# Hybrid state-space and forgetting-attention layer with gated merge, projection and LayerNorm

A Trainium2 kernel in Tile, and a series of changes to it. Each change is traced through the code, then its result is given.

Dense projections run as three TensorE matmuls per 128-row slice on operands split into high and low `F32R` parts, while a `Flow` generator interleaves the work of the previous head group or pair. In the attention part, `pair` follows a timed `plan`: for each query block j of 256 queries it stores negated scores in `S[j, e]`, folds their minimum, takes `Exp`, multiplies with the values, and collects row sums in `rsum`. `norms` turns all 64 columns of `rsum` into reciprocals, and `normed` scales `gs` with them. Buffers rotate by tag: `st6` has two slots, while `fold`, `turn`, `sfold` and `rsum` have one each. Semaphores are generated from the recorded reads and writes, and a slot passes on only when every access to its earlier tile, wherever it stands in the code, has ended.

## The inputs

The reference program's inputs, by name, type and shape:

~~~text
x_prompt: float32 [1, 1024, 1024]
x_sample: float32 [8, 16, 1024]
cache_k: float32 [1, 8, 1024, 16, 64]
cache_v: float32 [1, 8, 1024, 16, 64]
cache_logf: float32 [1, 8, 1024, 16]
state_ssm: float32 [1, 8, 32, 64, 128]
state_conv: float32 [1, 8, 3, 4096]
w_in: float32 [1, 1024, 12336]
conv_w: float32 [1, 4, 4096]
conv_b: float32 [1, 4096]
dt_bias: float32 [1, 32]
a_log: float32 [1, 32]
d_skip: float32 [1, 32]
mnorm_w: float32 [1, 2048]
b_f: float32 [1, 16]
b_merge: float32 [1, 2048]
w_br_m: float32 [1, 2048, 1024]
w_br_a: float32 [1, 1024, 1024]
w_out: float32 [1, 1024, 1024]
ln_g: float32 [1, 1024]
ln_b: float32 [1, 1024]
~~~

## The kernel

This version passes the check below. Parts that the changes do not touch are left out, as marked.

~~~python
from contextlib import ExitStack
import numpy as np
import concourse.bacc as bacc
import concourse.bass as bass
import concourse.tile as tile
from concourse import mybir
from concourse._compat import with_exitstack
from concourse.bass_utils import run_bass_kernel_spmd
F32 = mybir.dt.float32
F32R = mybir.dt.float32r
BF16 = mybir.dt.bfloat16
AF = mybir.ActivationFunctionType
ALU = mybir.AluOpType
PSUM = bass.MemoryType.PSUM
DRAM = bass.MemoryType.DRAM
P = 128
D = 1024
KT = 8
SEQ = 1024
NB = 8
NS = 8
T = SEQ + P
CW = 384
NCH = 3
PAD = 3
SW = 19
EPS = 1e-5
DN_ALPHA = 2.0 ** 0.25
BIG = 1.0e30
QSCALE = -0.125
GATES_SSD = 6
GATES_FOX = 4
Z0, XS0, B0, C0, DT0 = 0, 2048, 4096, 5120, 6144
Q0, K0, V0, F0, G0, MM0, MA0 = 6176, 7200, 8224, 9248, 9264, 10288, 11312
GROUP_ORDER = ("z0", "x0", "x1", "z1", "b", "c")
def in_tiles():
    order = []
    for g in range(8):
        at = {"z0": Z0 + 256 * g, "z1": Z0 + 256 * g + 128, "x0": XS0 + 256 * g, "x1": XS0 + 256 * g + 128,
              "b": B0 + 128 * g, "c": C0 + 128 * g}
        order += [(at[n], 0.5 if n[0] == "z" else None) for n in GROUP_ORDER]
    gates = [(MM0 + 128 * j, 0.5) for j in range(8)] + [(MA0 + 128 * j, 0.5) for j in range(8)]
    order += gates[:GATES_SSD]
    for hp in range(8):
        order += [(V0 + 128 * hp, None), (G0 + 128 * hp, 0.5), (Q0 + 128 * hp, QSCALE), (K0 + 128 * hp, None)]
    return order + gates[GATES_SSD:]
def conv_order():
    return [ct for g in range(8) for ct in (2 * g, 2 * g + 1, 16 + g, 24 + g)]
CONST_COLS = {}
# ... lines 50 to 71 left out
def masks():
    i = np.arange(P)
    st, t = i // 16, i % 16
    b4, q = i // 32, i % 16
    out = []
    for half in range(2):
        out.append(~((st[None, :] == (4 * half + b4)[:, None]) & (t[None, :] <= q[:, None])))
    out += [np.ones((P, P), bool), i[:, None] > i[None, :], np.zeros((P, P), bool)]
    return np.ascontiguousarray(np.stack([np.where(m, BIG, 0.0) for m in out], 1).astype(np.float32))
class Flow:
    def __init__(self):
        self.gen, self.wait, self.later = None, 0.0, []
    def start(self, gen):
        self.drain()
        self.gen, self.wait = gen, 1.0
    def step(self):
        try:
            self.wait += next(self.gen)
        except StopIteration:
            self.gen = None
    def tick(self):
        for item in self.later[:]:
            item[0] -= 1
            if item[0] <= 0:
                self.later.remove(item)
                item[1]()
        self.wait -= 1.0
        while self.gen is not None and self.wait <= 0:
            self.step()
    def after(self, ticks, fn):
        self.later.append([ticks, fn])
    def drain(self):
        while self.gen is not None:
            self.step()
        while self.later:
            self.later.pop(0)[1]()
@with_exitstack
def trunk_step(ctx: ExitStack, tc: tile.TileContext, I, O):
    nc = tc.nc
    ve, ac, po, te, sy = nc.vector, nc.scalar, nc.gpsimd, nc.tensor, nc.sync
    dr = ctx.enter_context(tc.tile_pool(name="dr", bufs=1, space=DRAM))
    ps = ctx.enter_context(tc.tile_pool(name="ps", bufs=1, space=PSUM))
    cp = ctx.enter_context(tc.tile_pool(name="cp", bufs=1))
    wp = ctx.enter_context(tc.tile_pool(name="wp", bufs=2))
    flow = Flow()
    def pt(tag, name):
        return ps.tile([P, 512], F32, tag=tag, name=name, bufs=2)
    banks = ["d"]
    def bank(name):
        banks.append(banks.pop(0))
        return pt(banks[-1], name)
    def ch(c):
        return slice(c * CW, (c + 1) * CW)
    ym_d = dr.tile([16, P, T], F32, name="ym_d")
    ya_d = dr.tile([8, P, T], F32, name="ya_d")
    ss_d = dr.tile([8, T], F32, name="ss_d")
    rs_d = dr.tile([8, T], F32, name="rs_d")
    mn_d = dr.tile([8, 4, 2, 256], F32, name="mn_d")
    cs_d = dr.tile([P, SEQ + P], F32, name="cs_d")
    up_d = dr.tile([8, P, 768], F32, name="up_d")
    ac_d = dr.tile([32, T], F32, name="ac_d")
    rc_d = dr.tile([8, 4, 2, 256], F32, name="rc_d")
    gate_d = dr.tile([16, P, T], F32, name="gate_d")
    ident = cp.tile([P, P], F32, name="ident")
    ident_bf = cp.tile([P, P], BF16, name="ident_bf")
    ckt = cp.tile([P, 8, 16], F32, name="ckt")
    dcol = cp.tile([P, 16], F32, name="dcol")
    mcol = cp.tile([P, 16], F32, name="mcol")
    bcol = cp.tile([P, 16], F32, name="bcol")
    epst = cp.tile([P, 1], F32, name="epst")
# ... lines 142 to 146 left out
    def fetch():
        if todo:
            src, scale, cols = todo.pop(0)
            i = count[0]
            count[0] += 1
            raw = wp.tile([P, 1024], F32, tag="wr", name=f"wr{i}")
            with tc.high_priority(6000 if i > 1 else 0):
                sy.dma_start(raw[:, :cols], src)
            raws.append((i, raw, scale, cols))
    def split(more=True):
# ... lines 157 to 159 left out
        hi = wp.tile([P, 1024], F32R, tag="wh", name=f"wh{i}")
        lo = wp.tile([P, 1024], F32R, tag="wl", name=f"wl{i}")
# ... lines 162 to 172 left out
    def next_w():
        w = ready.pop(0)
        split()
        return w
    def passes(out, n, wcol, rhs):
        for k in range(n):
            wh, wl = wcol(k)
            xh, xl = rhs(k)
            te.matmul(out, wh, xh, start=(k == 0), stop=False)
            te.matmul(out, wh, xl, start=False, stop=False)
            te.matmul(out, wl, xh, start=False, stop=(k == n - 1))
            if k % 2:
                flow.tick()
    xp = ctx.enter_context(tc.tile_pool(name="xp", bufs=1))
    def x_slots(name):
        return [(xp.tile([P, KT, CW], F32R, tag=f"xhi{c}", name=f"{name}h{c}"),
                 xp.tile([P, KT, CW], F32R, tag=f"xlo{c}", name=f"{name}l{c}")) for c in range(NCH)]
    def dense(rhs, evac, m=P):
        hi, lo = next_w()
        for c in range(NCH):
            d = bank(f"d{count[0]}_{c}")[:m, :CW]
            passes(d, KT, lambda k: (hi[:, k * m:(k + 1) * m], lo[:, k * m:(k + 1) * m]),
                   lambda k: (rhs[c][0][:, k, :], rhs[c][1][:, k, :]))
            evac(c, d)
    X = x_slots("x")
    ssd_stack = ExitStack()
    s1 = ssd_stack.enter_context(tc.tile_pool(name="s1", bufs=1))
    nacum = s1.tile([P, 9, 32], F32, name="nacum")
    wdt = s1.tile([P, 9, 32], F32, name="wdt")
    dtm = s1.tile([P, 9, 32], F32, name="dtm")
    ea = s1.tile([P, 8, 32], F32, name="ea")
    eas = s1.tile([P, 8, 32], F32, name="eas")
    xac = s1.tile([P, 32], F32, name="xac")
    ones = s1.tile([P, 32], F32, name="ones")
    cw = s1.tile([P, 32, 4], F32, name="cw")
    cb = s1.tile([P, 32], F32, name="cb")
    ncol = I["const"].shape[1]
    cst = s1.tile([P, ncol], F32, name="cst")
    ceo = s1.tile([P, 2, 4, 2, 16], F32, name="ceo")
    def C(n):
        at, w = CONST_COLS[n]
        return cst[:, at:at + w]
    spa = ssd_stack.enter_context(tc.tile_pool(name="spa", bufs=1))
    lazy = {}
    pro_stack = ExitStack()
    pp = pro_stack.enter_context(tc.tile_pool(name="pp", bufs=1))
    dbf = pp.tile([48, 1], F32, name="dbf")
    sgn = pp.tile([48, 1], F32, name="sgn")
    alog = pp.tile([P, 32], F32, name="alog")
    dsk = pp.tile([P, 32], F32, name="dsk")
    clf = pp.tile([P, 8, P], F32, name="clf")
    sfx = pp.tile([P, SEQ + 1], F32, name="sfx")
    nsf = pp.tile([P, SEQ], F32, name="nsf")
    catm = pp.tile([P, 9, 48], F32, name="catm")
    dtf = pp.tile([48, T], F32, name="dtf")
    ff = pp.tile([16, P], F32, name="ff")
    pre = pp.tile([P, 8, 16], F32, name="pre")
    acf = pp.tile([32, T], F32, name="acf")
    cpro = pp.tile([P, I["const2"].shape[1]], F32, name="cpro")
    fones = pp.tile([P, P], F32, name="fones")
    def CP(n):
        at, w = CONST_COLS[n]
        return cpro[:, at:at + w]
# ... lines 236 to 239 left out
    for c in range(NCH):
        for h in range(4):
            k = slice(2 * h, 2 * h + 2)
            xr = pp.tile([P, 2, CW], F32, tag="xr", name=f"xr{c}_{h}", bufs=4)
# ... lines 244 to 259 left out
    def evac_dtf(c, d):
        ve.tensor_scalar(dtf[:, ch(c)], d, dbf[:, 0:1], sgn[:, 0:1], ALU.add, ALU.mult)
    dense(X, evac_dtf, m=48)
    def tables():
# ... lines 264 to 279 left out
        u, e, s, s2, pl = (pp.tile([P, W9], F32, name=n) for n in ("u", "e", "s", "s2", "pl"))
# ... lines 281 to 328 left out
        ma = pp.tile([P, 8, 32], F32, name="ma")
# ... lines 330 to 336 left out
        for b in range(1, 8):
            ve.tensor_tensor(pre[:, b, :], pre[:, b - 1, :], q3v[:, b - 1, 32:48], ALU.add)
        ve.tensor_tensor(ckt[:], ckt[:], pre[:], ALU.add)
        ac.activation(ea[:], q3v[:, :, 0:32], AF.Exp)
        yield 2
# ... lines 342 to 345 left out
        for c in range(NCH):
            d = pt("t", f"fm{c}")
            for j in range(3):
                b = 3 * c + j
                te.matmul(d[:48, j * P:(j + 1) * P], catm[:, b, :], C("tri") if b < 8 else C("bd"),
                          start=True, stop=True)
            ac.copy(acf[:, ch(c)], d[0:32, :CW])
# ... lines 353 to 359 left out
    def conv_dense(ct, name, sconv, nconv):
        out, raws_ = [], []
        def evac(c, d):
            raw = spa.tile([P, PAD + 256 + 8 * SW], F32, tag="raw", name=f"raw{name}_{c}", bufs=5)
            acc = spa.tile([P, CW], F32, tag="acc", name=f"acc{name}_{c}", bufs=16)
            n = CW if c < 2 else 256
            w3, bias = cw[:, ct, 3:4], cb[:, ct:ct + 1]
            if c == 0:
                po.memset(raw[:, 0:PAD], 0.0)
            else:
                po.tensor_copy(raw[:, 0:PAD], raws_[-1][:, CW:CW + PAD])
            ac.copy(raw[:, PAD:PAD + n], d[:, :n])
            ac.activation(acc[:], d, AF.Identity, bias=bias, scale=w3)
            parts = [(acc[:, :n], lambda j: raw[:, j:j + n])]
            if c == 2:
                sv = raw[:, PAD + 256:].rearrange("p (b w) -> p b w", w=SW)
                po.tensor_copy(sv[:, :, 0:3], sconv.rearrange("p (b w) -> p b w", w=3))
                ac.copy(sv[:, :, 3:], d[:, 256:].rearrange("p (b w) -> p b w", w=16))
                parts.append((acc[:, 256:].rearrange("p (b w) -> p b w", w=16), lambda j: sv[:, :, j:j + 16]))
                po.tensor_copy(nconv[:, 0:3], raw[:, 256:259])
                po.tensor_copy(nconv[:, 3:].rearrange("p (b w) -> p b w", w=3), sv[:, :, 16:])
            for a, src in parts:
                for j in range(3):
                    ve.scalar_tensor_tensor(a, src(j), cw[:, ct, j:j + 1], a, ALU.mult, ALU.add)
            ac.activation(raw[:, :CW], acc[:], AF.Tanh)
            ve.scalar_tensor_tensor(acc[:], raw[:, :CW], 1.0, acc[:], ALU.add, ALU.mult)
            raws_.append(raw)
            out.append(acc)
        dense(X, evac)
        return out
    def silu_dense(pool, tag, name, bufs, whole=None):
        out = []
        def evac(c, d):
            if whole is None:
                z = pool.tile([P, CW], F32, tag=tag, name=f"{name}_{c}", bufs=bufs)[:]
            else:
                z = whole[:, ch(c)]
            ac.activation(z, d, AF.Tanh)
            ve.scalar_tensor_tensor(z, z, 1.0, d, ALU.add, ALU.mult)
            out.append(z)
        dense(X, evac)
        return out
    def group_dense(g):
        sconv = spa.tile([P, 4, 24], F32, tag="sconv", name=f"sconv{g}", bufs=2)
        nconv = spa.tile([P, 4, 27], F32, tag="nconv", name=f"nconv{g}", bufs=2)
# ... lines 405 to 407 left out
        for n in GROUP_ORDER:
            if n[0] == "z":
                r[n] = silu_dense(spa, "z", f"z{g}{n}", 9)
            else:
                i, at = ct[n]
                r[n] = conv_dense(i, f"{g}{n}", sconv[:, at, :], nconv[:, at, :])
        sy.dma_start(O["conv"][g], nconv[:])
        return r
    def group(g, r):
        sp = lazy["spb"]
        xs, z, Bf, Cf = [r["x0"], r["x1"]], [r["z0"], r["z1"]], r["b"], r["c"]
        s0 = sp.tile([P, 8, 256], F32, tag="s0", name=f"s0_{g}", bufs=1)
        sy.dma_start(s0[:], I["state_ssm"][g])
        hs = slice(4 * g, 4 * g + 4)
        Y = 2.25
        st = {"S": None}
        xdt, wx, bt, Sb, mm, ces, yps, cbms = {}, {}, {}, {}, {}, {}, {}, {}
        sqs = sp.tile([P, 3, CW], F32, tag="sqs", name=f"sqs{g}", bufs=1)
        def transp(b):
# ... lines 427 to 431 left out
            xdt[b] = sp.tile([P, 4, 64], F32, tag="xdt", name=f"xdt{g}_{b}", bufs=4)
            wx[b] = sp.tile([P, 4, 64], F32, tag="wx", name=f"wx{g}_{b}", bufs=4)
            bt[b] = sp.tile([P, P], F32, tag="bt", name=f"bt{g}_{b}", bufs=3)
            ve.tensor_tensor(xdt[b][:], tp[:, :256].rearrange("p (h d) -> p h d", h=4),
                             dtm[:, b, hs][:, :, None].to_broadcast([P, 4, 64]), ALU.mult)
            po.tensor_tensor(wx[b][:], xdt[b][:], wdt[:, b, hs][:, :, None].to_broadcast([P, 4, 64]), ALU.mult)
            if b < 8:
                ac.copy(bt[b][:], tp[:, 256:384])
                return
            parts = sp.tile([P, 768], F32R, tag="parts", name=f"parts{g}", bufs=1)
# ... lines 442 to 445 left out
            ac.copy(wh, wv)
            po.tensor_tensor(wl, wv, wh.bitcast(F32), ALU.subtract)
            sy.dma_start(up_d[g], parts[:].bitcast(F32))
        def stack():
            stk = sp.tile([112, 4, 384], F32R, tag="stk", name=f"stk{g}", bufs=1)
            src = up_d[g].rearrange("(q i t) c -> i t q c", q=4, i=2)
            for i in range(2):
                for r, (b0, w0) in enumerate(((0, 256), (0, 512), (128, 256))):
                    rows_ = slice(64 * i + 16 * r, 64 * i + 16 * r + 16)
                    sy.dma_start(stk[rows_, :, 0:128].bitcast(F32), src[i][:, :, b0:b0 + 128])
                    sy.dma_start(stk[rows_, :, 128:384].bitcast(F32), src[i][:, :, w0:w0 + 256])
            return stk
        def cbt(c):
            cbp = pt("t", f"cb{g}_{c}")
            for j in range(3):
                js = slice(j * P, (j + 1) * P)
                te.matmul(cbp[:, js], Bf[c][:, js], Cf[c][:, js], start=True, stop=True)
            cbm = sp.tile([P, 3, P], F32, tag="cbm", name=f"cbm{g}_{c}", bufs=2)
            n = 3 if c < 2 else 2
            ve.tensor_tensor(cbm[:, :n, :], cbp[:, :n * P].rearrange("p (j l) -> p j l", j=n),
                             C("tri")[:, None, :].to_broadcast([P, n, P]), ALU.mult)
            if c == 2:
                ve.tensor_tensor(cbm[:, 2, :], cbp[:, 256:CW], C("bd"), ALU.mult)
            cbms[c] = cbm
        def states(c):
# ... lines 471 to 478 left out
            for b, dv in zip(blks, dS):
                Sb[b] = S = st["S"]
                Sn = sp.tile([P, 4, 64], F32, tag="S", name=f"S{g}_{b}", bufs=4)
                if S is None:
                    ac.copy(Sn[:], dv)
                else:
                    po.tensor_tensor(Sn[:], S[:], ea[:, b, hs][:, :, None].to_broadcast([P, 4, 64]), ALU.mult)
                    ve.tensor_tensor(Sn[:], Sn[:], dv, ALU.add)
                st["S"] = Sn
        def rows(c, i):
            for e in range(2):
                h = 4 * g + 2 * i + e
                ce = sp.tile([P, CW], F32, tag="ce", name=f"ce{c}_{h}", bufs=4)
                sy.dma_start(ce[:], ac_d[h:h + 1, ch(c)].to_broadcast([P, CW]))
                ces[c, 2 * i + e] = ce
        def decay(c, i):
            w = CW if c < 2 else 256
            for e in range(2):
                h = 4 * g + 2 * i + e
                m = sp.tile([P, 3, P], F32, tag="m", name=f"m{c}_{h}", bufs=4)
                ce = ces[c, 2 * i + e]
                for j in range(3):
                    b = 3 * c + j
                    ve.tensor_scalar(m[:, j, :], ce[:, j * P:(j + 1) * P], nacum[:, b, h:h + 1], 0.0,
                                     ALU.add, ALU.min)
                ac.activation(ce[:, :w], ce[:, :w], AF.Exp)
                ac.activation(m[:], m[:], AF.Exp)
                ve.tensor_tensor(m[:], m[:], cbms[c][:], ALU.mult)
                po.tensor_tensor(ce[:, :w], ce[:, :w], Cf[c][:, :w], ALU.mult)
                mm[c, 2 * i + e] = m
        def readout(c, i):
# ... lines 510 to 523 left out
            yt = sp.tile([P, CW], F32, tag="yt", name=f"yt{g}_{c}_{i}", bufs=2)
            ve.scalar_tensor_tensor(yt[:], xs[i][c][:], dcol[:, 2 * g + i:2 * g + i + 1], yp[:, :CW],
                                    ALU.mult, ALU.add)
            zc = z[i][c]
            po.tensor_tensor(zc, zc, yt[:], ALU.mult)
            sy.dma_start(ym_d[2 * g + i][:, ch(c)], zc)
            if i == 0:
                ac.activation(sqs[:, c, :], zc, AF.Square)
            else:
                ac.activation(yt[:], zc, AF.Square)
                po.tensor_tensor(sqs[:, c, :], sqs[:, c, :], yt[:], ALU.add)
        def sample_out():
            cv = Cf[2][:, 256:].rearrange("p (j i w) -> p j i w", j=4, i=2)
            for i in range(2):
                po.tensor_copy(ceo[:, i, :, i, :], cv[:, :, i, :])
            yo = pt("u", f"yo{g}")
            for i in range(2):
# ... lines 541 to 544 left out
            yos = sp.tile([P, 4, 64], F32, tag="yos", name=f"yos{g}", bufs=1)
# ... lines 546 to 548 left out
        def sample_decay(q):
            sv = s0[:].rearrange("p b (h d) -> p b h d", h=4)
            for bb in range(2 * q, 2 * q + 2):
                po.tensor_tensor(sv[:, bb], sv[:, bb],
                                 eas[:, bb, hs][:, :, None].to_broadcast([P, 4, 64]), ALU.mult)
        def sample_state(h, stk):
            sv = s0[:].rearrange("p (h q i) c -> p h i q c", h=2, i=2)
            for i in range(2):
                up = pt("u", f"up{g}_{h}_{i}")
                rows_ = slice(64 * i, 64 * i + 48)
                for q in range(2):
                    te.matmul(up[:, 256 * q:256 * q + 256], stk[rows_, 2 * h + q, 0:128],
                              stk[rows_, 2 * h + q, 128:384], start=True, stop=True)
                part = sv[:, h, i]
                ve.tensor_tensor(part, part, up[:].rearrange("p (q c) -> p q c", q=2), ALU.add)
        rows(0, 0)
        rows(0, 1)
# ... lines 566 to 601 left out
        srow = sp.tile([P, CW], F32, tag="yt", name=f"srow{g}", bufs=2)
# ... lines 603 to 605 left out
    def gate_dense(j, pool, tag, bufs):
        def evac(c, d):
            t = pool.tile([P, CW], F32, tag=tag, name=f"gate{j}_{c}", bufs=bufs)
            ac.activation(t[:], d, AF.Tanh, bias=bcol[:, j:j + 1])
            sy.dma_start(gate_d[j][:, ch(c)], t[:])
        dense(X, evac)
    def halves(c):
        n = CW if c < 2 else 256
        return slice(0, n), slice(c * CW, c * CW + n)
    def pair_dense(hp):
        fp = lazy["fp"]
        r = {}
        vt = r["vt"] = fp.tile([P, 9, P], F32, tag="vt", name=f"vt{hp}", bufs=2)
        def evac_v(c, d):
            vf = fp.tile([P, CW], F32, tag="kv1", name=f"vf{hp}_{c}", bufs=3)
            ac.copy(vf[:], d)
            sy.dma_start(O["v"][hp][:, ch(c)], vf[:])
            def turn():
                tp = pt("y", f"vt{hp}_{c}")
                for j in range(3):
                    te.transpose(tp[:, j * P:(j + 1) * P], vf[:, j * P:(j + 1) * P], ident[:])
                ac.copy(vt[:, 3 * c:3 * c + 3, :], tp[:, :CW].rearrange("p (b d) -> p b d", b=3))
            flow.after(2, turn)
        dense(X, evac_v)
        gs = r["gs"] = fp.tile([P, T], F32, tag="gs", name=f"gs{hp}", bufs=2)
        silu_dense(fp, None, None, None, whole=gs)
        qst = r["qst"] = [fp.tile([P, SEQ], F32R, tag=f"qst{e}", name=f"qst{hp}_{e}", bufs=1) for e in range(2)]
        qbd = r["qbd"] = fp.tile([P, 8, 2, 16], F32, tag="qbd", name=f"qbd{hp}", bufs=2)
        po.memset(qbd[:], 0.0)
        def evac_q(c, d):
            a, b = halves(c)
            for e in range(2):
                hr = slice(64 * e, 64 * e + 64)
                lr = slice(64 - 64 * e, 128 - 64 * e)
                ac.copy(qst[e][hr, b], d[hr, a])
                ve.tensor_tensor(qst[e][lr, b], d[hr, a], qst[e][hr, b].bitcast(F32), ALU.subtract)
                if c == 2:
                    ve.tensor_copy(qbd[hr, :, e, :], d[hr, 256:].rearrange("p (b w) -> p b w", w=16))
        dense(X, evac_q)
        kh = r["kh"] = [fp.tile([P, SEQ], F32R, tag=f"kh{e}", name=f"kh{hp}_{e}", bufs=1) for e in range(2)]
        kl = r["kl"] = [fp.tile([P, SEQ], F32R, tag=f"kl{e}", name=f"kl{hp}_{e}", bufs=1) for e in range(2)]
        knew = r["knew"] = fp.tile([P, P], F32, tag="knew", name=f"knew{hp}", bufs=2)
        def evac_k(c, d):
            a, b = halves(c)
            kf = fp.tile([P, CW], F32, tag="kv1", name=f"kf{hp}_{c}", bufs=3)
            ac.copy(kf[:], d)
            sy.dma_start(O["k"][hp][:, ch(c)], kf[:])
            if c == 2:
                po.tensor_copy(knew[:], kf[:, 256:])
            for e in range(2):
                hr = slice(64 * e, 64 * e + 64)
# ... lines 657 to 663 left out
    def pair(hp, r):
        fp = lazy["fp"]
        X_ = mybir.AxisListType.X
        vt, gs, qst, qbd, kh, kl, knew = (r[n] for n in ("vt", "gs", "qst", "qbd", "kh", "kl", "knew"))
        rsum = fp.tile([P, 4, 16], F32, tag="rsum", name=f"rsum{hp}", bufs=1)
        def kv(src, name):
            t = fp.tile([P, 4, 512], F32, tag="kv", name=name, bufs=2)
            sy.dma_start(t[:], src)
            return t
        kvs = [kv(I["cache_k"][hp, 0, i], f"kc{hp}_0_{i}") for i in range(2)]
        S, minr, mb = {}, {}, {}
        def rows_of(j):
            tag, n = ("st8", 8) if j == 3 else ("st6", 6)
            if j == 0:
                for e in range(2):
                    S[0, e] = S[1, e][:, 4:6, :]
                return
            for e in range(2):
                t = fp.tile([P, n, 256], F32, tag=tag, name=f"st{hp}_{j}_{e}", bufs=2)
                S[j, e] = t[:, 0:2 * j + 2, :] if j > 1 else t
        def scores(j, i):
            if i == 0:
                rows_of(j)
            qs = slice(256 * j, 256 * j + 256)
            for e in range(2):
# ... lines 689 to 695 left out
                for x in range(2):
                    kb = 2 * i + x
                    o, col = sps[:, 256 * x:256 * x + 256], ckt[:, kb, h:h + 1]
                    if i == j:
                        at = 2 + 1 - x
                        ve.scalar_tensor_tensor(S[j, e][:, kb, :], o, col,
                                                mask_bf[:, at:at + 2, :].rearrange("p a q -> p (a q)"),
                                                ALU.add, ALU.add)
                    else:
                        ac.activation(S[j, e][:, kb, :], o, AF.Identity, bias=col)
            if i == 0:
                S[j, "f"] = fp.tile([P, 2, 256], F32, tag="fold", name=f"fm{hp}_{j}", bufs=1)
            for e in range(2):
                f = S[j, "f"][:, e, :]
                for kb in (2 * i, 2 * i + 1)[i == 0:]:
                    ve.tensor_tensor(f, S[j, e][:, 0, :] if kb == 1 else f, S[j, e][:, kb, :], ALU.min)
        def turn(f, out, op, name):
            t = fp.tile([P, 256], F32, tag="turn", name=f"t{name}", bufs=1)
            ve.transpose(t[:], f)
            ve.tensor_reduce(out, t[:].rearrange("p (b k) -> p b k", k=32), X_, op)
        def across(src, m, op, name):
            tp = pt("y", f"ac{name}{hp}")
            te.transpose(tp[:m, :P], src, ident[:])
            row = fp.tile([64, 32], F32, tag="row", name=f"row{name}{hp}", bufs=2)
            ve.tensor_reduce(row[:m, :], tp[:m, :P].rearrange("p (g q) -> p q g", g=4), X_, op)
            return row
        def mins(j, at, unit):
            if unit not in minr:
                minr[unit] = fp.tile([P, 2, 16], F32, tag="minr", name=f"minr{hp}_{unit}", bufs=2)
            for e in range(2):
                turn(S[j, "f"][:, e, :], minr[unit][:, at, 8 * e:8 * e + 8], ALU.min, f"m{hp}_{j}_{e}")
        def share(unit, js):
            n, j0 = len(js), js[0]
            row = across(minr[unit][:, 0:n, :].rearrange("p j b -> p (j b)"), 16 * n, ALU.min, f"m{unit}_")
            sy.dma_start(mn_d[hp, j0:j0 + n].rearrange("j e (b q) -> (j e b) q", q=32), row[:16 * n, :])
            t = fp.tile([P, 2 if unit == "a" else 1, 2, 256], F32, tag="mb" if unit == "b" else "mb2",
                        name=f"mb{hp}_{unit}", bufs=1)
            sy.dma_start(t[:, 0:n], mn_d[hp, j0:j0 + n].rearrange("j e q -> (j e q)")[None].to_broadcast([P, 512 * n]))
            for i, j in enumerate(js):
                mb[j] = t[:, i]
        def weights(j, part, parts):
            n = 2 * j + 2
            k0, k1 = n * part // parts, n * (part + 1) // parts
            for e in range(2):
                w = S[j, e][:, k0:k1, :]
                eng = ve if j < 2 else po
                eng.tensor_tensor(w, w, mb[j][:, e, None, :].to_broadcast([P, k1 - k0, 256]), ALU.subtract)
                ac.activation(w, w, AF.Exp, scale=-1.0)
        def values(j, part=0, parts=1):
            n = 2 * j + 2
            if part == 0:
                S[j, "o"] = pt("u", f"o{hp}_{j}")
            o = S[j, "o"]
            for kb in range(n * part // parts, n * (part + 1) // parts):
                q0 = P if kb == n - 1 else 0
                for e in range(2):
                    te.matmul(o[64 * e:64 * e + 64, q0:256], vt[:, kb, 64 * e:64 * e + 64], S[j, e][:, kb, q0:256],
                              start=(kb == 0), stop=(kb == n - 1))
            if part == parts - 1:
                qs = slice(256 * j, 256 * j + 256)
                ve.tensor_tensor(gs[:, qs], gs[:, qs], o[:, :256], ALU.mult)
        def sums(j):
            n = 2 * j + 2
            for e in range(2):
                f = fp.tile([P, 256], F32, tag="sfold", name=f"fs{hp}_{j}_{e}", bufs=1)
                for kb in range(1, n):
                    po.tensor_tensor(f[:], S[j, e][:, 0, :] if kb == 1 else f[:], S[j, e][:, kb, :], ALU.add)
                turn(f[:], rsum[:, j, 8 * e:8 * e + 8], ALU.add, f"s{hp}_{j}_{e}")
        def turned(prob, nb, name, turn):
            PT = fp.tile([P, 9, P], F32, tag="st6", name=f"PT{name}", bufs=2)
            for i, b0 in enumerate(range(0, nb, 4)):
                m = min(4, nb - b0)
                tp = pt("y", f"tp{name}_{b0}")
                for j in range(m):
                    te.transpose(tp[:, j * P:(j + 1) * P], prob[:, (b0 + j) * P:(b0 + j + 1) * P], ident[:])
                src = tp[:, :m * P].rearrange("p (b d) -> p b d", b=m)
                if (i + turn) % 2:
                    ac.copy(PT[:, b0:b0 + m, :], src)
                else:
                    ve.tensor_copy(PT[:, b0:b0 + m, :], src)
            return PT
        def reduce_to(prob, ks, sps, bias, mn, i):
            ve.tensor_tensor_reduce(prob[:, ks], sps, bias, scale=1.0, scalar=3.0e38, op0=ALU.add, op1=ALU.min,
                                    accum_out=mn[:, i:i + 1])
        def softmax(prob, mn, sums):
            ve.tensor_reduce(mn[:, 3:4], mn[:, 0:3], X_, ALU.min)
            ac.activation(prob[:], prob[:], AF.Exp, bias=mn[:, 3:4], scale=-1.0, accum_out=sums)
        st = {}
        biases = {}
        def s_bias(half, i):
            if (half, i) in biases or half > 1:
                return
            r0 = hp * 16 + half * 8
            w = 512 if i < 2 else P
            t = biases[half, i] = fp.tile([P, w], F32, tag="sbias", name=f"sb{hp}_{half}_{i}", bufs=2)
            sy.dma_start(t[:], cs_d[r0:r0 + 8, None, 512 * i:512 * i + w].to_broadcast([8, 16, w]))
        def s_scores(half, i):
            if i == 0:
                prob = fp.tile([P, T], F32, tag="st8", name=f"ps{hp}_{half}", bufs=2)
                mn = fp.tile([P, 4], F32, tag="mn", name=f"mns{hp}_{half}", bufs=4)
                st[half] = dict(prob=prob, mn=mn)
            s_bias(half, i)
            s = st[half]
            w = 512 if i < 2 else P
            sps = pt("t", f"ss{hp}_{half}_{i}")
            if i == 2:
                te.matmul(sps[:, :P], ident_bf[:], mask_bf[:, half, :], start=True, stop=False)
            kc = kvs.pop(0) if i < 2 else None
            for j in range(4):
                ql = qbd[:, 4 * half + j].rearrange("p e q -> p (e q)")
                te.matmul(sps[32 * j:32 * j + 32, :w], ql, kc[:, j, :] if i < 2 else knew[:],
                          start=(i < 2), stop=True)
            ks = slice(512 * i, 512 * i + w)
            reduce_to(s["prob"], ks, sps[:, :w], biases[half, i][:], s["mn"], i)
            if i == 2:
                s["sums"] = fp.tile([P, 1], F32, tag="ssum", name=f"ssum{hp}_{half}", bufs=2)
                softmax(s["prob"], s["mn"], s["sums"][:])
                ve.reciprocal(s["sums"][:], s["sums"][:])
            if i == 0:
                s_bias(half, 1)
            elif half == 0 or i == 1:
                s_bias(half + (i == 2), (i + 1) % 3)
        def s_values(half, part):
# ... lines 819 to 821 left out
            vc = kvs.pop(0)
            for kb in range(4 * part, (4, 9)[part]):
                for j in range(4):
                    rhs = vc[:, j, (kb % 4) * P:(kb % 4) * P + P] if kb < 8 else vt[:, 8, :]
                    te.matmul(s["o"][32 * j:32 * j + 32, :P], s["PT"][:, kb, 32 * j:32 * j + 32], rhs,
                              start=(kb == 0), stop=(kb == 8))
            if part == 1:
                s["os"] = fp.tile([P, P], F32, tag="os", name=f"os{hp}_{half}", bufs=1)
                ve.tensor_scalar(s["os"][:], s["o"][:, :P], s["sums"][:, 0:1], None, ALU.mult)
        def s_out(half):
            tp = pt("y", f"sot{hp}_{half}")
            te.transpose(tp[:, :P], st[half]["os"][:], ident[:])
            tv = tp[:, :P].rearrange("p (b e q) -> p b e q", b=4, e=2)
            gv = gs[:, SEQ + 64 * half:SEQ + 64 * half + 64].rearrange("p (b q) -> p b q", b=4)
            for e in range(2):
                hr = slice(64 * e, 64 * e + 64)
                ve.tensor_tensor(gv[hr], gv[hr], tv[hr, :, e, :], ALU.mult)
        def more_k(half, i):
            kvs.append(kv(I["cache_k"][hp, half, i], f"kc{hp}_{half}_{i}"))
        def more_v(half, i):
            kvs.append(kv(I["cache_v"][hp, half, i], f"vc{hp}_{half}_{i}"))
        def turn_s(half):
            st[half]["PT"] = turned(st[half]["prob"], 9, f"s{hp}_{half}", half)
        def norms():
            row = across(rsum[:].rearrange("p j b -> p (j b)"), 64, ALU.add, "s")
            ve.reciprocal(row[:], row[:])
            sy.dma_start(rc_d[hp].rearrange("j e (b q) -> (j e b) q", q=32), row[:])
            for i in range(2):
                rb = S["rb", i] = fp.tile([P, 2, 256], F32, tag="sbias", name=f"rb{hp}_{i}", bufs=2)
                for e in range(2):
                    sy.dma_start(rb[64 * e:64 * e + 64],
                                 rc_d[hp][2 * i:2 * i + 2, e, :][None].to_broadcast([64, 2, 256]))
        def normed():
            for i in range(2):
                qs = slice(512 * i, 512 * i + 512)
                po.tensor_tensor(gs[:, qs], gs[:, qs], S["rb", i][:].rearrange("p j q -> p (j q)"), ALU.mult)
        s_bias(0, 0)
        plan = [
            (0.0, (scores, 3, 0)),
            (1.3, (scores, 3, 1)),
            (2.6, (scores, 3, 2)),
            (3.9, (scores, 3, 3), (mins, 3, 0, "b")),
            (5.2, (scores, 1, 0)),
            (6.5, (scores, 1, 1), (mins, 1, 1, "a")),
            (7.2, (share, "b", (3,))),
            (7.8, (scores, 0, 0), (mins, 0, 0, "a")),
            (10.5, (weights, 3, 0, 4)),
            (11.5, (share, "a", (0, 1))),
            (12.0, (weights, 3, 1, 4)),
            (13.5, (weights, 3, 2, 4), (values, 3, 0, 4)),
            (15.0, (weights, 3, 3, 4), (values, 3, 1, 4)),
            (15.6, (weights, 1, 0, 1), (weights, 0, 0, 1)),
            (16.5, (values, 3, 2, 4)),
            (18.0, (values, 3, 3, 4)),
            (18.5, (values, 1)),
            (19.2, (values, 0), (sums, 1), (sums, 0), (sums, 3)),
            (19.9, (scores, 2, 0)),
            (21.1, (scores, 2, 1)),
            (22.3, (scores, 2, 2), (mins, 2, 0, "c")),
            (23.5, (s_scores, 0, 0), (more_k, 1, 0)),
            (24.8, (s_scores, 0, 1), (more_k, 1, 1)),
            (26.0, (share, "c", (2,))),
            (27.0, (s_scores, 0, 2)),
            (28.5, (s_scores, 1, 0), (more_v, 0, 0), (weights, 2, 0, 3)),
            (30.0, (s_scores, 1, 1), (more_v, 0, 1), (weights, 2, 1, 3)),
            (31.5, (s_scores, 1, 2), (weights, 2, 2, 3)),
            (32.5, (values, 2, 0, 3)),
            (34.0, (values, 2, 1, 3)),
            (35.5, (values, 2, 2, 3), (sums, 2)),
            (36.5, (turn_s, 0)),
            (38.5, (turn_s, 1)),
            (40.0, (s_values, 0, 0), (more_v, 1, 0)),
# ... lines 894 to 908 left out
    lazy["spb"] = ssd_stack.enter_context(tc.tile_pool(name="spb", bufs=1))
# ... lines 910 to 918 left out
    lazy["fp"] = fp = fox_stack.enter_context(tc.tile_pool(name="fp", bufs=1))
    mask_bf = fp.tile([P, 5, P], BF16, name="mask_bf")
    for at, n in ((0, 2), (2, 3)):
        mk = fp.tile([P, n, P], F32, tag="sbias", name=f"mk{at}", bufs=2)
        sy.dma_start(mk[:], I["masks"][:, at:at + n, :])
        po.tensor_copy(mask_bf[:, at:at + n, :], mk[:])
    r = pair_dense(0)
    for hp in range(1, 8):
# ... lines 927 to 935 left out
    accp = mg.enter_context(tc.tile_pool(name="accp", bufs=1))
    acc = accp.tile([P, 8, T], F32, name="acc")
    m2 = ExitStack()
    mp = m2.enter_context(tc.tile_pool(name="mp", bufs=1))
    ssr = mp.tile([P, 72], F32, name="ssr")
# ... lines 941 to 945 left out
    def load_rows(src_y, kts, slots, norm):
        for i, kt in enumerate(kts):
            y = mp.tile([P, T], F32, tag="yr", name=f"yr{norm}{kt}", bufs=2)
            sy.dma_start(y[:], src_y[kt])
            if norm:
                g = kt // 2
                if kt % 2 == 0 or not rb:
                    rb[0] = mp.tile([P, T], F32, tag="rsb", name=f"rsb{kt}", bufs=1)
# ... lines 954 to 960 left out
    def a_slots(name):
        return [(mp.tile([P, 4, CW], F32R, tag=f"ahi{c}", name=f"{name}h{c}"),
                 mp.tile([P, 4, CW], F32R, tag=f"alo{c}", name=f"{name}l{c}")) for c in range(NCH)]
    def quarter(slots, evac):
        for u in range(4):
            wh, wl = next_w()
            for jj in range(2):
                for c in range(NCH):
                    d = bank(f"dq{count[0]}_{jj}_{c}")[:, :CW]
                    at = jj * 512
                    passes(d, 4, lambda k: (wh[:, at + k * P:at + k * P + P], wl[:, at + k * P:at + k * P + P]),
                           lambda k: (slots[c][0][:, k, :], slots[c][1][:, k, :]))
                    evac(2 * u + jj, c, d)
    def whole(slots, evac):
        for j in range(8):
            dense(slots, lambda c, d: evac(j, c, d))
# ... lines 977 to 986 left out
    flow.start(load_rows(ym_d, range(12, 16), A1, 1))
    whole(B0s, lambda j, c, d: ve.tensor_tensor(acc[:, j, ch(c)], acc[:, j, ch(c)], d, ALU.add))
    flow.drain()
    gt = {}
    def gate_in(j, c):
        t = mp.tile([P, CW], F32, tag="gt", name=f"g{j}_{c}", bufs=4)
        sy.dma_start(t[:], gate_d[j][:, ch(c)])
        return t
    def evac_m(j, c, d):
        a = acc[:, j, ch(c)]
        t = gate_in(j, c)
        ve.tensor_tensor(a, a, d, ALU.add)
        ve.scalar_tensor_tensor(a, t[:], 1.0, a, ALU.add, ALU.mult)
    B1s = x_slots("yb1")
    flow.start(load_rows(ya_d, range(0, 8), B1s, 0))
    quarter(A1, evac_m)
    flow.drain()
    def evac_a(j, c, d):
        a = acc[:, j, ch(c)]
        t = gate_in(8 + j, c)
        ve.scalar_tensor_tensor(t[:], t[:], 1.0, d, ALU.add, ALU.mult)
        po.tensor_tensor(a, a, t[:], ALU.add)
    whole(B1s, evac_a)
    m2.close()
    op = mg.enter_context(tc.tile_pool(name="op", bufs=1))
    wo = []
    for k in range(8):
        if k < 2:
            wo.append(ready.pop(0) if ready else None)
            if k == 0:
                split()
            continue
        raw = wp.tile([P, 1024], F32, tag="wr", name=f"wor{k}")
        hi = op.tile([P, 1024], F32R, name=f"woh{k}")
        lo = op.tile([P, 1024], F32R, name=f"wol{k}")
# ... lines 1022 to 1025 left out
    gb = xp.tile([P, 2, D], F32, tag="xhi2", name="gb")
    sy.dma_start(gb[:, 0, :], I["ln_g"].to_broadcast([P, D]))
    sy.dma_start(gb[:, 1, :], I["ln_b"].to_broadcast([P, D]))
    for c in range(NCH):
        uh = xp.tile([P, 8, CW], F32R, tag=f"xhi{c % 2}", name=f"uh{c}")
        ul = xp.tile([P, 8, CW], F32R, tag=f"xlo{c % 2}", name=f"ul{c}")
        xr = xp.tile([P, 3, D], F32, tag="xlo2", name=f"xres{c}")
# ... lines 1033 to 1036 left out
        for j in range(3):
            b = 3 * c + j
            js = slice(j * P, (j + 1) * P)
            r = op.tile([P, D], F32, tag="r", name=f"r{b}", bufs=3)
            w = 512 if b < 8 else 256
            st = op.tile([P, 4, 6], F32, tag="st", name=f"st{b}", bufs=2)
            mv = op.tile([P, 4], F32, tag="mv", name=f"mv{b}", bufs=2)
            for n in range(D // w):
                ns = slice(w * n, w * n + w)
                d = bank(f"out{b}_{n}")
                for k in range(8):
                    te.matmul(d[:, :w], uh[:, k, js], wo[k][0][:, ns], start=(k == 0), stop=False)
                    te.matmul(d[:, :w], uh[:, k, js], wo[k][1][:, ns], start=False, stop=False)
                    te.matmul(d[:, :w], ul[:, k, js], wo[k][0][:, ns], start=False, stop=(k == 7))
                ve.scalar_tensor_tensor(r[:, ns], xr[:, j, ns], DN_ALPHA, d[:, :w], ALU.mult, ALU.add)
                ve.bn_stats(st[:, n, :], r[:, ns])
            ve.bn_aggr(mv[:, 0:2], st[:, :D // w].rearrange("p n s -> p (n s)"))
            ac.activation(mv[:, 2:3], mv[:, 1:2], AF.Sqrt, bias=epst[:], scale=1.0)
            ve.reciprocal(mv[:, 2:3], mv[:, 2:3])
            for n in range(2):
                ns = slice(512 * n, 512 * n + 512)
                ve.scalar_tensor_tensor(r[:, ns], r[:, ns], mv[:, 0:1], gb[:, 0, ns], ALU.subtract, ALU.mult)
                ve.scalar_tensor_tensor(r[:, ns], r[:, ns], mv[:, 2:3], gb[:, 1, ns], ALU.mult, ALU.add)
                sy.dma_start(O["y"][b * P:(b + 1) * P, ns], r[:, ns])
    mg.close()
def host_inputs(a):
    f = {k: np.asarray(v) for k, v in a.items()}
    c = np.ascontiguousarray
    I = {}
# ... lines 1066 to 1069 left out
    def cols(m, at, n=P):
        return m[:, at:at + n].reshape(-1, P, n).transpose(1, 0, 2).reshape(P, -1)
# ... lines 1072 to 1074 left out
    def quarter(m):
        return [np.concatenate([cols(m, P * (2 * u)), cols(m, P * (2 * u + 1))], 1) for u in range(4)]
    def half(m):
        return [cols(m, P * j) for j in range(8)]
# ... lines 1079 to 1101 left out
OUTS = {"y": (T, D), "k": (8, P, T), "v": (8, P, T), "logf": (P, 9, 16), "ssm_p": (8, P, 256),
# ... lines 1103 to 1106 left out
    def heads(m):
        m = m.reshape(8, 2, 64, T).transpose(3, 0, 1, 2).reshape(T, 16, 64)
        return c(m[:SEQ][None, None]), c(m[SEQ:].reshape(1, 8, 16, 16, 64))
# ... lines 1110 to 1120 left out
def kernel(**inputs):
    arrays = host_inputs(inputs)
    nc = bacc.Bacc("TRN2", target_bir_lowering=False, num_devices=1)
    I = {n: nc.dram_tensor(f"in_{n}", a.shape, mybir.dt.from_np(a.dtype), kind="ExternalInput").ap()
         for n, a in arrays.items()}
    O = {n: nc.dram_tensor(f"out_{n}", s, F32, kind="ExternalOutput").ap() for n, s in OUTS.items()}
    with tile.TileContext(nc) as tc:
        trunk_step(tc, I, O)
    r = run_bass_kernel_spmd(nc, [{f"in_{n}": a for n, a in arrays.items()}], core_ids=[0])
    return host_outputs({n: r.results[0][f"out_{n}"] for n in OUTS})
~~~

## The check

Each version is built for the chip and then run in the instruction-level simulator with its race detector on. The run must end, and the outputs must be finite and agree with the reference within bounds. A version can fail by a data race (a PSUM bank conflict among them), a semaphore race, a deadlock, NaN or inf, wrong values, a read of memory that it has not written, or a refusal by the build. The simulator fills memory that was never written with NaN and refuses most reads of bytes that still belong to an earlier tile. Tile gives a tile its slot at its first write; tiles of one tag take their slots in the order in which the code first writes them, while other ready work may be reordered; a deadlock over slots is found when the kernel is built.

## Change 1, to the kernel above

~~~diff
--- before.py
+++ after.py
@@ -860,11 +860,11 @@
             (0.0, (scores, 3, 0)),
             (1.3, (scores, 3, 1)),
             (2.6, (scores, 3, 2)),
-            (3.9, (scores, 3, 3), (mins, 3, 0, "b")),
-            (5.2, (scores, 1, 0)),
-            (6.5, (scores, 1, 1), (mins, 1, 1, "a")),
+            (3.9, (scores, 3, 3)),
+            (5.2, (scores, 1, 0), (mins, 3, 0, "b")),
+            (6.5, (scores, 1, 1)),
             (7.2, (share, "b", (3,))),
-            (7.8, (scores, 0, 0), (mins, 0, 0, "a")),
+            (7.8, (scores, 0, 0), (mins, 1, 1, "a"), (mins, 0, 0, "a")),
             (10.5, (weights, 3, 0, 4)),
             (11.5, (share, "a", (0, 1))),
             (12.0, (weights, 3, 1, 4)),
@@ -878,7 +878,7 @@
             (19.9, (scores, 2, 0)),
             (21.1, (scores, 2, 1)),
             (22.3, (scores, 2, 2), (mins, 2, 0, "c")),
-            (23.5, (s_scores, 0, 0), (more_k, 1, 0)),
+            (23.5, (s_scores, 0, 0), (more_k, 1, 0), (sums, 1), (sums, 0)),
             (24.8, (s_scores, 0, 1), (more_k, 1, 1)),
             (26.0, (share, "c", (2,))),
             (27.0, (s_scores, 0, 2)),
~~~

The change places each `mins` call for j = 3 and j = 1 after the next `scores` call, and adds `(sums, 1)` and `(sums, 0)` at 23.5 while keeping those at 19.2. Two things are to be checked: whether each `fold` tile can be read by `mins` before its one slot passes on, and whether the 23.5 reads of `S[1, e]` can finish before `S[2, e]` needs the `st6` slots.

`fold` has `bufs=1`. The tile of j = 3 is read by `(mins, 3, 0, "b")`; the next one is first written by the `ALU.min` line in `(scores, 1, 0)`, now earlier in the code. That write waits, but `mins` for j = 3 needs only its finished fold, a `turn` slot and a `minr` slot, so it runs and frees the slot. `(mins, 1, 1, "a")` likewise needs nothing that `(scores, 0, 0)` writes. This place holds.

Both `st6` slots belong to `S[1, 0]` and `S[1, 1]`, whose blocks 4:6 are `S[0, e]`. The 23.5 calls read them, so the first write of `S[2, 0]` in `(scores, 2, 0)` waits for those reads of one of the two tiles. There `sums(1)` fills the one `sfold` slot for e = 0. Its `turn` tile comes, in tag order, after the two of `(mins, 2, 0, "c")`, which transpose `S[2, "f"]`, folded from `S[2, e]`. So that `sfold` tile is never read, e = 1 gets no slot, these calls' reads of `S[1, 1]` and `S[0, e]` do not come, and both `st6` slots stay held. The circle closes in a deadlock.

Verdict: it deadlocks.

Result: the version deadlocked.

~~~text
DeadlockException: Deadlock detected!
Tile qbd2_11696 (needed by I-11697, InstMemset from kernel.py::634) is waiting for a slot of tag 'qbd' of pool 'fp' (bufs=2); all of that tag's slots are held by qbd0_9922, qbd1_10669.
Tile kc0_1_0_10694 (needed by I-10695, InstDMACopy from kernel.py::671) is waiting for a slot of tag 'kv' of pool 'fp' (bufs=2); all of that tag's slots are held by kc0_0_0_10154, kc0_0_1_10156.
Tile sb0_0_2_10732 (needed by I-10733, InstDMACopy from kernel.py::791) is waiting for a slot of tag 'sbias' of pool 'fp' (bufs=2); all of that tag's slots are held by sb0_0_0_10158, sb0_0_1_10692.
Tile st0_2_0_10585 (needed by I-10592, InstActivation from kernel.py::705) is waiting for a slot of tag 'st6' of pool 'fp' (bufs=2); all of that tag's slots are held by st0_1_0_10278, st0_1_1_10279.
[cut]
~~~

## Change 2, to the kernel above

~~~diff
--- before.py
+++ after.py
@@ -860,11 +860,11 @@
             (0.0, (scores, 3, 0)),
             (1.3, (scores, 3, 1)),
             (2.6, (scores, 3, 2)),
-            (3.9, (scores, 3, 3), (mins, 3, 0, "b")),
-            (5.2, (scores, 1, 0)),
-            (6.5, (scores, 1, 1), (mins, 1, 1, "a")),
+            (3.9, (scores, 3, 3)),
+            (5.2, (scores, 1, 0), (mins, 3, 0, "b")),
+            (6.5, (scores, 1, 1)),
             (7.2, (share, "b", (3,))),
-            (7.8, (scores, 0, 0), (mins, 0, 0, "a")),
+            (7.8, (scores, 0, 0), (mins, 1, 1, "a"), (mins, 0, 0, "a")),
             (10.5, (weights, 3, 0, 4)),
             (11.5, (share, "a", (0, 1))),
             (12.0, (weights, 3, 1, 4)),
@@ -874,7 +874,7 @@
             (16.5, (values, 3, 2, 4)),
             (18.0, (values, 3, 3, 4)),
             (18.5, (values, 1)),
-            (19.2, (values, 0), (sums, 1), (sums, 0), (sums, 3)),
+            (19.2, (values, 0), (sums, 3)),
             (19.9, (scores, 2, 0)),
             (21.1, (scores, 2, 1)),
             (22.3, (scores, 2, 2), (mins, 2, 0, "c")),
~~~

The change places each `mins` call for j = 3 and j = 1 after the next `scores` call, and takes `(sums, 1)` and `(sums, 0)` out of the 19.2 entry. Two things are to be checked: whether each `fold` tile can be read by `mins` before its one slot passes to the next, and whether all of `rsum` is written before `norms` reads it.

`fold` has one slot. In `(scores, 1, 0)` the first `ALU.min` into the tile of j = 1 waits until the tile of j = 3 is released, which includes the reads by `(mins, 3, 0, "b")` placed after it. Those reads need the fold finished in `(scores, 3, 3)`, one `turn` slot and one `minr` slot, none of which depends on j = 1. They run and the slot passes on. `(mins, 1, 1, "a")` needs the fold finished in `(scores, 1, 1)`, a `turn` slot and a `minr` slot, and nothing of j = 0, so the tile of j = 0 gets the slot after it.

`rsum` column 16j + 8e + b is written only by the `turn` at the end of `sums(j)`. The printed plan now calls `sums` for 3 at 19.2 and for 2 at 35.5. No later entry calls it for 1 or 0: such a read would hold the two `st6` slots that `S[2, e]` takes from 19.9 on, and the kernel above, whose later entries are the same, does not deadlock.

Columns 0 to 31 are therefore never written, yet `norms` reads all 64 and inverts them. `S["rb", 0]` carries j = 0 and 1, and `normed` multiplies `gs` for queries 0 to 511 by reciprocals of leftover bytes. Those prompt rows of the first output are wrong.

Verdict: it gives wrong values.

Result: the version gave wrong values.

~~~text
output 0 (1, 1024, 1024): relative error 2.570e-01 (under 2e-2 is asked for); farthest at (0, 414, 455): -3.3634138107299805 for 2.975905179977417
output 1 (8, 16, 1024): relative error 5.260e-06 (under 2e-2 is asked for); farthest at (7, 6, 837): 1.2039052248001099 for 1.2038646936416626
output 2 (1, 1, 1024, 16, 64): relative error 3.241e-07 (under 2e-2 is asked for); farthest at (0, 0, 120, 1, 4): -0.21459700167179108 for -0.21459472179412842
output 3 (1, 1, 1024, 16, 64): relative error 3.244e-07 (under 2e-2 is asked for); farthest at (0, 0, 975, 13, 28): -0.5966336727142334 for -0.5966323018074036
output 4 (1, 1, 1024, 16): relative error 1.352e-06 (under 2e-2 is asked for); farthest at (0, 0, 25, 15): -0.47419145703315735 for -0.47419583797454834
[cut]
~~~

## Change 3, to the kernel above

~~~diff
--- before.py
+++ after.py
@@ -860,11 +860,11 @@
             (0.0, (scores, 3, 0)),
             (1.3, (scores, 3, 1)),
             (2.6, (scores, 3, 2)),
-            (3.9, (scores, 3, 3), (mins, 3, 0, "b")),
-            (5.2, (scores, 1, 0)),
-            (6.5, (scores, 1, 1), (mins, 1, 1, "a")),
+            (3.9, (scores, 3, 3)),
+            (5.2, (scores, 1, 0), (mins, 3, 0, "b")),
+            (6.5, (scores, 1, 1)),
             (7.2, (share, "b", (3,))),
-            (7.8, (scores, 0, 0), (mins, 0, 0, "a")),
+            (7.8, (scores, 0, 0), (mins, 1, 1, "a"), (mins, 0, 0, "a")),
             (10.5, (weights, 3, 0, 4)),
             (11.5, (share, "a", (0, 1))),
             (12.0, (weights, 3, 1, 4)),
@@ -874,11 +874,11 @@
             (16.5, (values, 3, 2, 4)),
             (18.0, (values, 3, 3, 4)),
             (18.5, (values, 1)),
-            (19.2, (values, 0), (sums, 1), (sums, 0), (sums, 3)),
+            (19.2, (values, 0), (sums, 3)),
             (19.9, (scores, 2, 0)),
             (21.1, (scores, 2, 1)),
             (22.3, (scores, 2, 2), (mins, 2, 0, "c")),
-            (23.5, (s_scores, 0, 0), (more_k, 1, 0)),
+            (23.5, (s_scores, 0, 0), (more_k, 1, 0), (sums, 1), (sums, 0)),
             (24.8, (s_scores, 0, 1), (more_k, 1, 1)),
             (26.0, (share, "c", (2,))),
             (27.0, (s_scores, 0, 2)),
~~~

The change places each `mins` call for j = 3 and j = 1 after the next `scores` call, and moves `(sums, 1)` and `(sums, 0)` from 19.2 to 23.5. Two things are to be checked: whether `sums` can finish reading `S[1, e]` before `S[2, e]` needs the `st6` slots, given the order of `turn` and `sfold` tiles, and whether `mins` can read each `fold` tile before its slot passes on.

`st6` has two slots, held by the tiles of `S[1, 0]` and `S[1, 1]`; `S[0, e]` is blocks 4:6 of the same tiles. `(scores, 2, 0)` at 19.9 first writes `S[2, 0]` and waits until every read of one of them has ended, including those of `sums` at 23.5.

`sums(1)` can start: its adds for e = 0 fill the single `sfold` slot. The `turn` that reads it needs a `turn` tile, and in tag order the two of `(mins, 2, 0, "c")` at 22.3 are written first. Their `ve.transpose` reads `S[2, "f"]`, folded from `S[2, e]`, which has no slot. So the `sfold` tile of e = 0 is never released, e = 1 cannot begin, `sums` does not read `S[1, 1]`, and `sums(0)` behind it does not read `S[0, 0]` in the other tile. Both `st6` slots stay held, and the circle is closed.

The `fold` place has no circle: `mins` for j = 3 needs only its own finished fold, plus `turn` and `minr` slots, before the write in `(scores, 1, 0)`; `mins` for j = 1 needs nothing from `(scores, 0, 0)`. The build stops in a deadlock at `S[2, 0]`.

Verdict: it deadlocks.

Result: the version deadlocked.

~~~text
DeadlockException: Deadlock detected!
Tile qbd2_11648 (needed by I-11649, InstMemset from kernel.py::634) is waiting for a slot of tag 'qbd' of pool 'fp' (bufs=2); all of that tag's slots are held by qbd0_9922, qbd1_10645.
Tile kc0_1_0_10670 (needed by I-10671, InstDMACopy from kernel.py::671) is waiting for a slot of tag 'kv' of pool 'fp' (bufs=2); all of that tag's slots are held by kc0_0_0_10154, kc0_0_1_10156.
Tile sb0_0_2_10708 (needed by I-10709, InstDMACopy from kernel.py::791) is waiting for a slot of tag 'sbias' of pool 'fp' (bufs=2); all of that tag's slots are held by sb0_0_0_10158, sb0_0_1_10668.
Tile st0_2_0_10561 (needed by I-10568, InstActivation from kernel.py::705) is waiting for a slot of tag 'st6' of pool 'fp' (bufs=2); all of that tag's slots are held by st0_1_0_10278, st0_1_1_10279.
[cut]
~~~
